# A change to a kernel

A Trainium2 kernel in raw Bass. Each change is traced through the code before it is run; then its result is given, and at the end why.

## The inputs

From the reference program:

~~~python
D_MODEL = 1024
BATCH = 1
SEQ = 256
DEPTH = 2
N_A_LAYERS = DEPTH // 2
N_B_LAYERS = DEPTH - N_A_LAYERS
N_DENSE = (DEPTH + 1) // 2
N_MOE = DEPTH // 2
CONV_K = 31
N_HEADS = 16
HEAD_DIM = D_MODEL // N_HEADS
MOBA_BLOCK = 256
MOBA_TOPK = 3
Q_CHUNK = 32
D_FF = ((8 * D_MODEL // 3 + 255) // 256) * 256
N_EXPERTS = 8
TOP_K_EXPERTS = 2
D_FF_EXPERT = 7 * D_MODEL // 2
ALPHA = (2.0 * DEPTH) ** 0.25
BETA = (8.0 * DEPTH) ** -0.25
LN_EPS = 1e-5
NEG_INF = -1e30
ADA_INIT = 0.5
DEPTH_2 = 1
CHUNK = 64
N_PREV_CHUNKS = 8
BAND = (N_PREV_CHUNKS + 1) * CHUNK
HEAD_DIM_2 = 64
N_HEADS_ATTN = 8
N_HEADS_RWKV = 8
D_ATTN = N_HEADS_ATTN * HEAD_DIM_2
D_RWKV = N_HEADS_RWKV * HEAD_DIM_2
REL_CLIP = 128
DECAY_LORA = 64
AAA_LORA = 64
MV_LORA = 32
GATE_LORA = 160
N_GROUPS = 4
EXPERTS_PER_GROUP = 8
N_EXPERTS_2 = N_GROUPS * EXPERTS_PER_GROUP
TOP_K_IN_GROUP = 2
D_EXPERT = 256
D_PLE = 256
DEEPNORM_ALPHA = (2 * DEPTH_2) ** 0.25
DEEPNORM_BETA = (8 * DEPTH_2) ** -0.25
Q0 = 0
def setup_inputs(seed=0):
    out = dict(first_inputs(seed))
    for name, value in second_inputs(seed + 1).items():
        if name != "x":
            out[name + "_2"] = value
    return out
def setup_inputs(seed=0):
    import zlib
    import numpy as np
    out = dict(_drawn_inputs(seed))
    spreads = {}
    factors = {'ada_b': 3.056,
     'conv_in_b': 4.486,
     'conv_dw_b': 4.397,
     'conv_norm_b': 5.362,
     'conv_out_b': 3.159,
     'kv_ada_b': 4.901,
     'router_b': 2.863,
     'rel_bias_2': 36.92,
     'decay_up_2': 7.658,
     'aaa_base_2': 6.919,
     'k_k_2': 54.183,
     'k_a_2': 8.0,
     'r_k_2': 3.43,
     'gn_g_2': 29.677,
     'gn_b_2': 38.956,
     'router_grp_bias_2': 8.0,
     'router_exp_bias_2': 21.713,
     'w_branch_attn_2': 2.682}
    for name, (base, spread) in spreads.items():
        noise = np.random.default_rng([zlib.crc32(name.encode()), seed]).standard_normal(out[name].shape)
        drawn = base * np.exp(spread * noise) if base else spread * noise
        out[name] = jnp.asarray(drawn.astype(out[name].dtype))
    for name, factor in factors.items():
        out[name] = (out[name] * factor).astype(out[name].dtype)
    return out
~~~

## The kernel

This version passes the check below. Parts that the changes do not touch are left out, as marked.

~~~python
import math
from contextlib import ExitStack
import concourse.bass as bass
from concourse import mybir
F32 = mybir.dt.float32
F32R = mybir.dt.float32r
I32 = mybir.dt.int32
ALU = mybir.AluOpType
ACT = mybir.ActivationFunctionType
AX = mybir.AxisListType.X
P = 128
UNIT = 2048
# ... lines 13 to 18 left out
class Tally:
# ... lines 20 to 22 left out
        self.banks, self.rot, self.occupant = {}, {}, {}
    def sem(self, name):
        if name not in self.sems:
            self.sems[name] = self.ctx.enter_context(self.nc.semaphore(name.replace(" ", "_")))
        return self.sems[name]
    def mark(self, label, sem, value):
        self.marks[label] = (sem, value)
    def at(self, label):
        if label not in self.marks and not self.known:
            return self.sem("stored"), 1
        sem, value = self.marks.get(label) or self.known[label]
        return self.sem(sem), value
class Engine:
    def __init__(self, tally, eng, name):
        self.t, self.eng, self.name = tally, eng, name
        self.stage = "start"
        self.last = None
    def tick(self, label=None):
        name = f"{self.name} {self.stage}"
        self.t.count[name] = self.t.count.get(name, 0) + 1
        self.last = (name, self.t.count[name])
        if label:
            self.t.mark(label, *self.last)
        return self.t.sem(name)
    def own(self):
        return self.t.sem(self.last[0]), self.last[1]
# ... lines 49 to 61 left out
    at, n = {}, 0
# ... lines 63 to 68 left out
        at[name] = n
        n += rows
    return at, n
def block_pair(nc, A, out, known):
    D, S = 1024, A["x"].shape[1]
    KT, TT = D // P, S // P
# ... lines 75 to 87 left out
    def add(key, w, c0, cols=256, kt=KT, split=True, r0=0):
        src = w[r0:r0 + kt * P, c0:c0 + cols].rearrange("(k p) n -> p k n", p=P)
        units.append((key, split, kt, cols, src))
# ... lines 91 to 102 left out
        add(("conv g", j), w, D + 256 * j)
    ada(0, 2, 6)
    for j in range(4):
        add(("ada", 2, j), A["kv_ada_w"], 256 * j, split=False)
    for j in range(4):
        add(("conv_out", j), A["conv_out_w"][0], 256 * j)
    for j in range(4, 8):
        add(("ada", 2, j), A["kv_ada_w"], 256 * j, split=False)
    w13, w2 = A["ffn_w13"][0], A["ffn_w2"][0]
# ... lines 112 to 118 stand in the diff
    for j in range(NP):
        add(("ffn a", j), w13, 256 * j)
        add(("ffn b", j), w13, FF + 256 * j)
        if j:
            down(j - 1)
    down(NP - 1)
    ada(1, 1, 2)
    for j in range(4):
        add(("k", j), A["w_kv"], 256 * j)
# ... lines 128 to 184 left out
    at_unit = {u[0]: n for n, u in enumerate(units)}
# ... lines 186 to 192 left out
    with ExitStack() as ctx:
        T = Tally(nc, ctx, known)
        def sb(name, shape, dt=F32):
            return ctx.enter_context(nc.sbuf_tensor(name, shape, dt))
        raw_at = -(-nc.sbuf_base // 32) * 32
        ring_raw = sb("ring_raw", [P, RAW, UNIT])
        ring_hi = sb("ring_hi", [P, SPLIT, UNIT], F32R)
        ring_lo = sb("ring_lo", [P, SPLIT, UNIT], F32R)
# ... lines 201 to 207 stand in the diff
        GlF = nc.alloc_sbuf_tensor_at("GlF", [P, KT, S], F32, offset=g_at + 4 * KT * S)
        HhF = nc.alloc_sbuf_tensor_at("HhF", [P, KT, S], F32, offset=arena)
        HlF = nc.alloc_sbuf_tensor_at("HlF", [P, KT, S], F32, offset=arena + 4 * KT * S)
        tA, tB, tD, scr, tC = (sb(n, [P, KT, S]) for n in ("tA", "tB", "tD", "scr", "tC"))
        xg_hi = nc.alloc_sbuf_tensor_at("xg_hi", [P, 8, KT, P], F32R, offset=arena)
        xg_lo = nc.alloc_sbuf_tensor_at("xg_lo", [P, 8, KT, P], F32R, offset=arena + 4 * 8 * KT * P)
        cols = sb("cols", [P, KT, NROW])
        mods = sb("mods", [P, NV, KT])
# ... lines 216 to 235 left out
        before = sb("before", [P, P])
# ... lines 237 to 268 left out
        def weights(n):
            key, split, kt, c, _ = units[n]
            if split:
                s = split_before[n] % SPLIT
                return view(ring_hi, s, kt, c), view(ring_lo, s, kt, c)
            return view(ring_raw, n % RAW, kt, c), None
# ... lines 275 to 278 left out
        def take(pe, job, group="A"):
            i = T.rot.get(group, 0)
            T.rot[group] = i + 1
            b = GROUPS[group][i % len(GROUPS[group])]
            if T.occupant.get(b):
                pe.eng.wait_ge(*T.at("ev " + T.occupant[b]))
            T.occupant[b] = job
            T.banks[job] = b
            return bank[b]
        def ps(job):
            return bank[T.known.get("bank", {}).get(job, 0)]
# ... lines 290 to 348 left out
        def split_hi(act, upto):
            while nxt["act"] <= min(upto, len(units) - 1):
# ... lines 351 to 354 left out
                key, split, kt, c, _ = units[n]
# ... lines 356 to 363 left out
        def split_lo(dve, upto):
            while nxt["dve"] <= min(upto, len(units) - 1):
# ... lines 366 to 369 left out
                key, split, kt, c, _ = units[n]
# ... lines 371 to 382 left out
        def attention(pe, name, heads, Q, K, V, between=None):
# ... lines 384 to 405 left out
            def values(j):
# ... lines 407 to 410 left out
                for n in range(2):
                    h = 2 * j + n
                    mm(b[half(h)[1], 0:S], V[:, 0, 64 * h:64 * h + 64], prT[:, h % 3, 0:2 * P], start=True, stop=False,
                       skip_group_check=True)
                for n in range(2):
                    h = 2 * j + n
                    mm(b[half(h)[1], P:S], V[:, 1, 64 * h:64 * h + 64], prT[:, h % 3, 2 * P:3 * P], start=False,
                       stop=True, skip_group_check=True).then_inc(pe.tick(f"mm {name} o {h}"), 1)
# ... lines 419 to 428 left out
        def lora_pe(pe):
            mm = nc.tensor.matmul
            blk = lambda w, j, i: w[:, (2 * j + i) * P:(2 * j + i + 1) * P]
# ... lines 432 to 442 left out
        def gate_lora_pe(pe):
            mm = nc.tensor.matmul
            blk = lambda w, j, i: w[:, (2 * j + i) * P:(2 * j + i + 1) * P]
# ... lines 446 to 457 left out
        def head_sums_pe(pe, name, tile, ready):
            pe.eng.wait_ge(*T.at("head mask"))
            pe.eng.wait_ge(*T.at(ready))
# ... lines 461 to 465 left out
        def rwkv_pe(pe):
# ... lines 467 to 485 left out
            def tok(a):
                cs = slice(a * P, (a + 1) * P)
# ... lines 488 to 490 left out
            def outer(a, name, l, rr):
                cs = slice(a * P, (a + 1) * P)
# ... lines 493 to 552 left out
            def state_p(c):
# ... lines 554 to 556 left out
                for h in range(HEADS2):
                    r, i, _ = of_head(h)
# ... lines 559 to 561 left out
            def state_u(c):
                b0, _ = by_chunk(c)
# ... lines 564 to 573 left out
            def state_s(c):
                b0, _ = by_chunk(c)
# ... lines 576 to 587 left out
            def y_v(a):
# ... lines 589 to 591 left out
                for h in range(HEADS2):
                    mm(out_block(a, h), Vtok[:, a, 64 * h:64 * h + 64], ArkT[a][:, h, :], start=h < 2, stop=False,
                       skip_group_check=True)
            def y_s(c):
                _, t64 = by_chunk(c)
                a = c // 2
                pe.eng.wait_ge(*T.at(f"S {c}"))
                for h in range(HEADS2):
                    r, i, _ = of_head(h)
                    o = ps_y[a][r, i * P + 64 * (c % 2):i * P + 64 * (c % 2) + 64]
                    mm(o, Sc[r, i, :], rt_[r, i, t64], start=False, stop=False,
                       skip_group_check=True).then_inc(pe.tick(f"mm ys {c}"), 1)
            def y_u(a):
# ... lines 605 to 607 left out
                for h in range(HEADS2):
                    last = mm(out_block(a, h), U[:, 64 * h:64 * h + 64], ArbT[a][:, h, :], start=False, stop=True,
                              skip_group_check=True)
# ... lines 611 to 671 left out
        def shift_act(act):
            run = nc.scalar.activation
            act.eng.wait_ge(*T.at("mix 7"))
            run(tB[0:64, 7, :], tB[0:64, 4, :], ACT.Tanh).then_inc(act.tick("tanh w"), 1)
            run(tB[:, 5:7, :], tB[:, 5:7, :], ACT.Sigmoid).then_inc(act.tick("sigmoid g"), 1)
# ... lines 677 to 713 left out
        def rwkv_act(act):
# ... lines 715 to 761 left out
            run(gate_b[:, 0:4, :], gate_raw, ACT.Copy).then_inc(act.tick("gate raw"), 1)
# ... lines 763 to 785 left out
            act.eng.wait_ge(*T.at("gate raw"))
            for j in range(2):
                s = slice(4 * j, 4 * j + 4)
                run(gate_b[:, s, :], gate_b[:, s, :], ACT.Sigmoid).then_inc(act.tick("gate b"), 1)
# ... lines 790 to 795 left out
            for j in range(2):
                act.eng.wait_ge(*T.at(f"y out {j}"))
                s = slice(2 * j, 2 * j + 2)
                run(Hl[:, s, :], yw[:, s, :], ACT.Copy).then_inc(act.tick(f"hi wb {2 * j}"), 1)
# ... lines 800 to 808 left out
        def decay_dve(dve):
# ... lines 810 to 816 left out
            for k in range(4):
                for c in range(4):
                    cs = slice(64 * c, 64 * c + 64)
                    nc.vector.tensor_tensor_scan(uF[:, 256 * k + 64 * c:256 * k + 64 * c + 64],
                                                          ones[:, 0:64], wide[:, k, cs], 0.0, ALU.mult, ALU.add).then_inc(dve.tick(), 1)
# ... lines 822 to 868 left out
        def rwkv_dve(dve):
# ... lines 870 to 957 left out
            def y_lo(j):
                s, l = slice(2 * j, 2 * j + 2), slice(4 + 2 * j, 6 + 2 * j)
                dve.eng.wait_ge(*T.at(f"hi wb {2 * j}"))
                tt(Hl[:, l, :], yw[:, s, :], Hl[:, s, :].bitcast(F32), ALU.subtract).then_inc(dve.tick(f"lo wb {j}"), 1)
# ... lines 962 to 987 left out
        def tok_parts(m, j):
            s = (split_before[m.first] + 2) % SPLIT
            both = [ring[:, s, :].rearrange("p (a d) -> p a d", a=TT) for ring in (ring_hi, ring_lo)]
# ... lines 991 to 1000 left out
        def moe_pe(pe, m, H, counted=None):
# ... lines 1002 to 1065 left out
            def up(n, what, o):
# ... lines 1067 to 1072 left out
                wh, wl = (by_k(w) for w in halves(i))
# ... lines 1074 to 1079 left out
            def turn(n):
# ... lines 1081 to 1086 left out
                last.then_inc(pe.tick(f"mm {nm} turn {n}"), 1)
            def down(n):
# ... lines 1089 to 1097 left out
                for h, c in order:
                    i = m.unit(n, 4 + h)
                    wh, wl = (w.rearrange("p (k n) -> p k n", n=D) for w in halves(i))
                    o, ns = bank[DOWN + c][:, :], slice(512 * c, 512 * c + 512)
                    for k in range(2):
# ... lines 1103 to 1106 left out
                        last = mm(o, mh_hi[:, 2 * h + k, :], wl[:, k, ns], start=False, stop=end,
                                  skip_group_check=True)
                    if c:
                        finish(last, i, f"{nm} down {n}")
                    elif n == m.N - 1 and h:
                        last.then_inc(pe.tick(f"{nm} down half"), 1)
# ... lines 1113 to 1186 left out
        def moe_act(act, m, ahead=None, shifted=None):
# ... lines 1188 to 1193 left out
            def silu(n):
# ... lines 1195 to 1197 left out
                run(gate_act[n % 2], bank[gate_bank(n)][:, :], ACT.Silu).then_inc(act.tick(f"{nm} silu {n}"), 1)
            def turned(n):
                eng.wait_ge(*T.at(f"mm {nm} turn {n}"))
                run(mh_hi, bank[TURN][:, :].rearrange("p (k s) -> p k s", k=4), ACT.Copy)\
                    .then_inc(act.tick(f"{nm} turned_hi {n}"), 1)
            def y_hi(g):
                for c in range(2):
                    eng.wait_ge(*T.at(f"{nm} down half" if g == m.NG - 1 and c == 0 else f"{nm} down {(g + 1) * m.per - 1}"))
# ... lines 1206 to 1215 left out
            for j in range(4):
                act.eng.wait_ge(*T.at(f"mm {nm} tok {j}"))
                dst, _, src = tok_parts(m, j)
# ... lines 1219 to 1262 left out
        def moe_dve(dve, m, z, counted=None):
# ... lines 1264 to 1322 left out
            both = lambda t: t.unsqueeze(1).to_broadcast([P, TT, E])
# ... lines 1324 to 1328 left out
            tt(cum, cb[:, 0:2 * E].rearrange("p (a e) -> p a e", a=TT), both(off), ALU.add).then_inc(dve.tick(), 1)
            dve.eng.wait_ge(*dve.own())
            stt(has, cum, SLOTS - 0.5, sel[:, :, 0:E], ALU.is_lt, ALU.mult).then_inc(dve.tick(), 1)
            tt(slot, cum, both(first_slot[nm][:, :]), ALU.add).then_inc(dve.tick(), 1)
# ... lines 1333 to 1341 left out
            for hf in range(2):
                cs = slice(512 * hf, 512 * hf + 512)
                for a in range(TT):
                    ts(psel[:, a, cs], slots[:, cs], rmax[:, a, 7:8], None, ALU.is_equal).then_inc(dve.tick(), 1)
# ... lines 1346 to 1402 left out
            def hidden(n):
                eng.wait_ge(*T.at(f"{nm} silu {n}"))
                eng.wait_ge(*T.at(f"{nm} up {n} 3"))
                if n >= 2:
                    eng.wait_ge(*T.at(f"mm {nm} turn {n - 2}"))
                g, src = n // m.per, bank[value_bank(n)]
                w = 512 if m.G == 1 else 256
                for e in range(512 // w):
                    cs = slice(e * w, (e + 1) * w)
# ... lines 1412 to 1519 left out
        def rest_dve(dve, m, z, again=None):
# ... lines 1521 to 1524 left out
            with when_full(dve, m):
# ... lines 1526 to 1553 left out
                for k in range(KT):
                    z(k, tC[:, k, :]).then_inc(R("dve"), 1)
# ... lines 1556 to 1576 left out
        def conv_dve(dve, blocks, done, count=None):
            left = [(k, i) for i in range(TAPS) for k in blocks if (k, i) not in done][:count]
            for k, i in left:
# ... lines 1580 to 1582 left out
                else:
                    dve.eng.wait_ge(*done[k, i - 1])
                    ins = nc.vector.scalar_tensor_tensor(tA[:, k, :], uT[:, k, i:i + S],
# ... lines 1586 to 1611 left out
        def softmax_exp(act, name, heads, dst, between=None):
# ... lines 1613 to 1678 left out
        def _(eng):
# ... lines 1680 to 1684 left out
            def load(n):
                _, _, kt, c, src = units[n]
# ... lines 1687 to 1715 left out
            def spread():
                sp.eng.wait_ge(*T.at("m1 done"))
                sp.eng.wait_ge(*T.at("rel ready"))
# ... lines 1719 to 1777 left out
        def _(eng):
# ... lines 1779 to 1848 left out
            eng.tensor_copy(rel[:, 0:P - 1], rel[:, P - 1:P].to_broadcast([HEADS2, P - 1])).then_inc(pool.tick("rel ready"), 1)
# ... lines 1850 to 1868 left out
        def _(eng):
            pe = Engine(T, eng, "pe")
            mm = nc.tensor.matmul
            def ready(n):
                if units[n][1]:
                    pe.eng.wait_ge(T.sem("hi_done"), split_before[n] + 1)
                    pe.eng.wait_ge(T.sem("lo_done"), split_before[n] + 1)
                else:
                    landed(pe, n)
            def unit_end(ins, n, job=None):
                ins.then_inc(T.sem("unit_done"), 1)
                if job:
                    T.mark("mm " + job, "unit_done", done_at(n))
            def columns(key, job, Xh, Xl, fresh=None, group="A"):
                n = at_unit[key]
                kt, c = units[n][2], units[n][3]
                jobs = [job] if c <= 2 * P else [f"{job}.{i}" for i in range(c // (2 * P))]
                banks = [take(pe, i, group) for i in jobs]
                ready(n)
                wh, wl = weights(n)
                for blk in range(c // P):
                    o = banks[blk // 2][:, (blk % 2) * S:(blk % 2 + 1) * S]
                    for k in range(kt):
                        if fresh and blk == 0:
                            pe.eng.wait_ge(*T.at(f"hi {fresh} {k // 2 if fresh == 'convo' else k}"))
                            pe.eng.wait_ge(*T.at(f"lo {fresh} {k if fresh == 'a1 o' else k // 2}"))
                        cs = slice(blk * P, (blk + 1) * P)
                        mm(o, wh[:, k, cs], Xh[:, k, :], start=(k == 0), stop=False)
                        mm(o, wh[:, k, cs], Xl[:, k, :], start=False, stop=False)
                        last = mm(o, wl[:, k, cs], Xh[:, k, :], start=False, stop=(k == kt - 1))
                unit_end(last, n)
                for i in jobs:
                    T.mark("mm " + i, "unit_done", n + 1)
            def columns_by_block(named, Xh, Xl, fresh):
                ns = [at_unit[key] for key, _ in named]
                banks = [take(pe, job) for _, job in named]
                for k in range(KT):
                    pe.eng.wait_ge(*T.at(f"hi {fresh} {k // 2 if fresh == 'convo' else k}"))
                    pe.eng.wait_ge(*T.at(f"lo {fresh} {k // 2}"))
                    for n, b, (_, job) in zip(ns, banks, named):
                        if k == 0:
                            ready(n)
                        wh, wl = weights(n)
                        for blk in range(2):
                            o, cs = b[:, blk * S:(blk + 1) * S], slice(blk * P, (blk + 1) * P)
                            mm(o, wh[:, k, cs], Xh[:, k, :], start=(k == 0 and blk == 0), stop=False,
                               skip_group_check=True)
                            mm(o, wh[:, k, cs], Xl[:, k, :], start=False, stop=False, skip_group_check=True)
                            last = mm(o, wl[:, k, cs], Xh[:, k, :], start=False, stop=(k == KT - 1),
# ... lines 1918 to 1923 stand in the diff
                ready(n)
                wh, wl = weights(n)
                kt, c = units[n][2], units[n][3]
                for t in range(TT):
                    o = b[:, t * c:(t + 1) * c]
                    ts = slice(t * P, (t + 1) * P)
                    for k in range(kt):
                        mm(o, Xh[:, k, ts], wh[:, k, :], start=(k == 0), stop=False)
                        mm(o, Xl[:, k, ts], wh[:, k, :], start=False, stop=False)
                        last = mm(o, Xh[:, k, ts], wl[:, k, :], start=False, stop=(k == kt - 1))
                unit_end(last, n, job)
            to_turn = []
            def adaptive(l, j, turned):
                n = at_unit[("ada", l, j)]
                if j % 2 == 0:
                    take(pe, f"ada {l} {j // 2}")
                b = bank[T.banks[f"ada {l} {j // 2}"]]
                ready(n)
                w, _ = weights(n)
                for k in range(KT):
                    q = 32 * (k % 4)
                    last = mm(b[q:q + 32, (j % 2) * 256:(j % 2) * 256 + 256], cpad[:, k, :], w[:, k, :],
                              start=(k < 4), stop=(k >= 4), skip_group_check=True)
                unit_end(last, n, f"ada {l} {j // 2}" if j % 2 else None)
# ... lines 1948 to 1951 left out
            def turn_row(turned):
# ... lines 1953 to 1958 left out
                last.then_inc(pe.tick(f"mm turn {l} {p}"), 1)
            def transposes(job, pairs, group="A"):
                b = take(pe, job, group)
# ... lines 1962 to 1964 left out
            def keep_busy(n, group="A"):
# ... lines 1966 to 1968 left out
                for _ in range(n):
                    mm(bank[b][:, 0:P], ident[:, :], means[:, :], start=True, stop=True)
            pe.keep_busy = keep_busy
            def ln_stats(name, z, before=0, behind=0, order=range(KT), between=None, summed=False):
# ... lines 1973 to 1975 left out
                b = take(pe, "ln " + name)
                if summed:
                    pe.eng.wait_ge(*T.at(f"sum {name} 2"))
                    for k in range(2):
                        mm(b[:, 0:S], means[:, :], tC[:, k, :], start=(k == 0), stop=False)
# ... lines 1981 to 1990 left out
                b = take(pe, "lv " + name)
# ... lines 1992 to 2022 left out
            def conv_a_0(b, blk, k0):
                wh, wl = weights(at_unit["conv a", 0])
                o, cs = b[:, blk * S:(blk + 1) * S], slice(blk * P, (blk + 1) * P)
# ... lines 2026 to 2042 left out
            for j in range(4):
                if j:
                    columns(("conv a", j), f"conv a {j}", Hh, Hl)
                columns(("conv g", j), f"conv g {j}", Hh, Hl)
            b2 = take(pe, "turn rest", "B")
            rest = lambda l, p: b2[:, 4 * (p - 4):4 * (p - 4) + 4]
            for what, which in conv_order:
# ... lines 2050 to 2052 left out
                if what == "swap":
                    k = which
                    pe.eng.wait_ge(*T.at(f"ev dx {k}"))
                    mm(dw[:, 0:S], perm[:, :], swapped, start=False, stop=True, skip_group_check=True)\
# ... lines 2057 to 2059 left out
                if i == 0:
                    dw, dx = take(pe, f"dw {k}", "C"), take(pe, f"dx {k}", "C")
                    pe.eng.wait_ge(*T.at(f"ev conv a {k // 2}"))
                for tap in (i, i + 1):
# ... lines 2064 to 2066 left out
                    for r in range(2):
                        rows = slice(64 * r, 64 * r + 64)
                        at = rows if tap == i else slice(64 - 64 * r, 128 - 64 * r)
                        last = mm((dw if tap == i else dx)[at, 0:S], diag[k, tap][rows, :], uT[rows, k, tap:tap + S],
                                  start=(i == 0), stop=(tap + 2 > last_tap(k)), skip_group_check=True)
# ... lines 2072 to 2078 left out
            for j in range(4):
                if j:
                    columns(("conv_out", j), f"out0 {j}", Gh, Gl)
                else:
                    columns_by_block([(("conv_out", 0), "out0 0")], Gh, Gl, "convo")
                    b3 = take(pe, "turn kv", "B")
                    for _ in range(2):
# ... lines 2086 to 2089 left out
            pe.stage = "ffn"
            acc = []
            late = list(range(4))
            def turned(l, p):
                if p % 2 == 0:
                    take(pe, f"turn {l} {p // 2}", "C" if p == 10 else "A")
                return bank[T.banks[f"turn {l} {p // 2}"]][:, 4 * (p % 2):4 * (p % 2) + 4]
            def ffn_down(j):
                n = at_unit[("ffn2", j)]
                if j == 0:
                    acc.extend(take(pe, f"ffn acc {i}", "D") for i in range(4))
                pe.eng.wait_ge(*T.at(f"fh {j}"))
                pe.eng.wait_ge(*T.at(f"fl {j}"))
                ready(n)
                wh, wl = weights(n)
                for cb in range(KT):
                    cs = slice(cb * P, (cb + 1) * P)
                    o = acc[cb // 2][:, (cb % 2) * S:(cb % 2 + 1) * S]
                    for k in range(2):
                        g = 2 * (j % 4) + k
                        first = j == 0 and cb % 2 == 0 and k == 0
                        end = j == NP - 1 and k == 1
                        mm(o, wh[:, k, cs], Gh[:, g, :], start=first, stop=False, skip_group_check=True)
                        mm(o, wh[:, k, cs], Gl[:, g, :], start=False, stop=False, skip_group_check=True)
# ... lines 2114 to 2134 stand in the diff
            ln_stats("ln1", tA, between=lambda: adaptive(1, 6, None))
            adaptive(1, 7, None)
            turn_row(turned)
            turn_row(turned)
            keep_busy(8)
            pe.stage = "attn"
            columns_by_block([(("k", j), f"k {j}") for j in range(2)], Hh, Hl, "kv")
            for j in range(2, 4):
                columns(("k", j), f"k {j}", Hh, Hl)
            for j in range(4):
                rows_of(("v", j), f"v {j}", Hh, Hl)
            pe.eng.wait_ge(*T.at("Gh q"))
            pe.eng.wait_ge(*T.at("Gl q"))
            for j in range(4):
                columns(("q", j), f"q {j}", Gh, Gl)
# ... lines 2150 to 2154 left out
            attention(pe, "a1", HEADS, tD, tB, tC[:, :, :].rearrange("p (a k) t -> p a (k t)", a=TT), between)
            for j in range(4):
                columns(("wo", j), f"wo {j}", Hh, Hl, None if j else "a1 o")
# ... lines 2158 to 2169 left out
            columns_by_block([(("rw", j), f"rw {j}") for j in range(2)], Hh, Hl, "b2")
            for j in range(2, 8):
                columns(("rw", j), f"rw {j}", Hh, Hl)
            for j in range(2):
                rows_of(("v2", j), f"v2 {j}", Hh, Hl)
            lora_pe(pe)
            columns(("q2", 0), "q2 0", Hh, Hl)
            gate_lora_pe(pe)
            columns(("q2", 1), "q2 1", Hh, Hl)
            head_sums_pe(pe, "ss", norms, "k squared")
            for j in range(2):
                columns(("k2", j), f"k2 {j}", Hh, Hl)
            columns(("ga", 0), "ga 0", Hh, Hl)
            head_sums_pe(pe, "rk", wide, "r k")
            for j in range(1, 4):
                columns(("ga", j), f"ga {j}", Hh, Hl)
            def gate_unit(i):
                if i % 2 == 0 and i < 8:
                    columns(("gb", i // 2), f"gb {i // 2}", Hh, Hl)
# ... lines 2189 to 2192 left out
            for j in range(2):
                columns(("wa", j), f"wa {j}", Gh[:, 0:4, :], Gh[:, 4:8, :])
            for j in range(2):
                columns(("wb", j), f"wb {j}", Hl[:, 0:4, :], Hl[:, 4:8, :], None if j else "wb", "D")
            keep_busy(18)
            pe.eng.wait_ge(*T.at("Hh mix"))
            pe.eng.wait_ge(*T.at("Hl mix"))
            for j in range(4):
                columns(("w_out", j), f"w_out {j}", Hh, Gl)
# ... lines 2202 to 2208 left out
            def projected(i):
# ... lines 2210 to 2212 left out
                wh, wl = weights(n)
                for blk in (2 * i, 2 * i + 1):
                    o, cs = b[:, (blk % 2) * S:(blk % 2 + 1) * S], slice(blk * P, (blk + 1) * P)
# ... lines 2216 to 2239 left out
        def _(eng):
# ... lines 2241 to 2267 left out
            def row_out(l, p, ahead=2):
# ... lines 2269 to 2271 left out
                if n >= 3:
                    act.eng.wait_ge(*T.at("mm turn %d %d" % pairs[n - 3]))
# ... lines 2274 to 2277 left out
            run(cpad[:, :, 0], ps("ccol")[:, 0:KT], ACT.Silu).then_inc(act.tick("ev ccol"), 1)
# ... lines 2279 to 2336 left out
            for j in range(4):
                split_hi(act, at_unit[("conv g", j)] + 2)
                act.eng.wait_ge(*T.at(f"mm conv g {j}"))
                for b in range(2):
                    k = 2 * j + b
                    run(tC[:, k, :], ps(f"conv g {j}")[:, b * S:(b + 1) * S], ACT.Sigmoid,
                                 bias=col("conv_in_b", k, 1)).then_inc(act.tick(f"ev conv g {j}"), 1)
                T.mark(f"gate {j}", *act.last)
# ... lines 2345 to 2347 left out
            for j in range(4):
                act.eng.wait_ge(*T.at(f"normed conv {j}"))
                for k in (2 * j, 2 * j + 1):
                    run(tD[:, k, :], tA[:, k, :], ACT.Silu, bias=col("conv_norm_b", k),
# ... lines 2352 to 2358 left out
            def gated(l, v, key, job, bias=None):
                for j in range(4):
                    split_hi(act, at_unit[(key, j)] + 2)
                    if key == "wo" and j == 3:
# ... lines 2363 to 2365 left out
                    for b in range(2):
                        k = 2 * j + b
                        run(tB[:, k, :], ps(f"{job} {j}")[:, b * S:(b + 1) * S], ACT.Identity,
# ... lines 2369 to 2372 left out
            split_hi(act, at_unit[("ffn b", 0)])
            ln("ln0")
            affine_hi("ffnin", "ln0", Hh, range(0, 4))
            row_out(2, 2, 0)
            affine_hi("ffnin", "ln0", Hh, range(4, 6))
            row_out(2, 3, 0)
            affine_hi("ffnin", "ln0", Hh, range(6, KT))
            act.stage = "ffn"
            late = list(range(4))
# ... lines 2382 to 2400 stand in the diff
                                row_out(1, i // 2)
            split_hi(act, at_unit[("k", 1)])
            for i in range(4):
                act.eng.wait_ge(*T.at(f"ffn down {NP - 1}"))
                act.eng.wait_ge(*T.at("mods 0 5"))
                for b in range(2):
                    k = 2 * i + b
                    run(tB[:, k, :], ps(f"ffn acc {i}")[:, b * S:(b + 1) * S], ACT.Identity,
                                 scale=mod(0, 5, k)).then_inc(act.tick(f"ev ffn acc {i}"), 1)
                T.mark(f"gated ffn {i}", *act.last)
# ... lines 2411 to 2420 left out
            for j in range(4):
# ... lines 2422 to 2425 left out
                run(tB[:, 2 * j:2 * j + 2, :], ps(f"k {j}")[:, :].rearrange("p (k t) -> p k t", k=2),
                             ACT.Copy).then_inc(act.tick(f"ev k {j}"), 1)
                T.mark(f"a1 kT {j}", *act.last)
            V = tC[:, :, :].rearrange("p (a k) t -> p a (k t)", a=TT)
# ... lines 2430 to 2485 left out
            for key, dst, sc in (("q2", Q2, 0.125), ("k2", K2, 1.0)):
                for j in range(2):
                    split_hi(act, at_unit[(key, j)] + 2)
                    act.eng.wait_ge(*T.at(f"mm {key} {j}"))
                    run(dst[:, 2 * j:2 * j + 2, :],
                                 ps(f"{key} {j}")[:, :].rearrange("p (k t) -> p k t", k=2), ACT.Copy, scale=sc).then_inc(act.tick(f"ev {key} {j}"), 1)
# ... lines 2492 to 2562 left out
        def _(eng):
# ... lines 2564 to 2639 left out
            def sum_of_blocks(name, j):
                dve.eng.wait_ge(*dve.own())
                tt(tC[:, 0:2, :], tA[:, 0:2, :] if j == 1 else tC[:, 0:2, :], tA[:, 2 * j:2 * j + 2, :], ALU.add)\
                    .then_inc(dve.tick(f"sum {name} {j}"), 1)
            def residual(name, job, key, l=None):
                for j in range(4):
# ... lines 2646 to 2650 left out
                    for k in (2 * j, 2 * j + 1):
                        stt(tA[:, k, :], xT[:, k, :], ALPHA, tB[:, k, :], ALU.mult, ALU.add).then_inc(dve.tick(f"z {name} {k}"), 1)
# ... lines 2653 to 2663 left out
            def biased(job, vectors):
                for i, (l, v) in enumerate(vectors):
                    dve.eng.wait_ge(*T.at(f"mm turn {l} {2 * v + 1}"))
                for i, (l, v) in enumerate(vectors):
                    row = ROW["ada_b"] + VEC(l, v) if l < 2 else ROW["kv_ada_b"] + v
                    tt(mods[:, VEC(l, v), :], ps(job)[:, 8 * i:8 * i + 8], cols[:, :, row], ALU.add)\
                        .then_inc(dve.tick("ev " + job), 1)
                for l, v in vectors:
                    T.mark(f"mods {l} {v}", *dve.last)
            def first_half(h):
                for v in range(2):
                    dve.eng.wait_ge(*T.at(f"mm turn 0 {2 * v + h}"))
                for v in range(2):
                    s = slice(4 * h, 4 * h + 4)
                    tt(mods[:, VEC(0, v), s], ps(f"turn first {h}")[:, 4 * v:4 * v + 4],
                       cols[:, s, ROW["ada_b"] + VEC(0, v)], ALU.add).then_inc(dve.tick(f"ev turn first {h}"), 1)
# ... lines 2680 to 2682 left out
            for j in range(4):
# ... lines 2684 to 2690 left out
                s = slice(2 * j, 2 * j + 2)
                dve.eng.wait_ge(*T.at(f"hi conv {2 * j + 1}"))
                dve.eng.wait_ge(*dve.own())
                tt(Hl[:, s, :], tD[:, s, :], Hh[:, s, :].bitcast(F32), ALU.subtract).then_inc(dve.tick(f"lo conv {j}"), 1)
                if j == 1:
                    split_lo(dve, at_unit[("conv a", 0)])
            T.mark("Hl conv", *dve.last)
            done = {}
            for j in range(4):
                split_lo(dve, at_unit[("conv g", j)] + 2)
                dve.eng.wait_ge(*T.at(f"mm conv a {j}"))
                dve.eng.wait_ge(*T.at(f"gate {j}"))
                dve.eng.wait_ge(*T.at("u padded"))
                for b in range(2):
                    k = 2 * j + b
                    stt(uT[:, k, PAD:PAD + S], ps(f"conv a {j}")[:, b * S:(b + 1) * S],
                                 col("conv_in_b", k), tC[:, k, :], ALU.add, ALU.mult).then_inc(dve.tick(f"ev conv a {j}"), 1)
# ... lines 2708 to 2714 left out
            def in_conv_norm():
                split_lo(dve, at_unit[("conv_out", 0)])
                biased("turn rest", [(0, v) for v in range(2, 6)])
# ... lines 2718 to 2721 left out
            dve.eng.wait_ge(*T.at("mods 0 2"))
            tt(gb[:, :], cols[:, :, ROW["conv_out_b"]], mods[:, VEC(0, 2), :], ALU.mult).then_inc(dve.tick("gb"), 1)
            fold_in("ffnin")
            residual("ln0", "out0", "conv_out")
            ln("ln0", None, lambda: split_lo(dve, at_unit[("ffn b", 0)]), ("ffnin", tD, Hl, Hh))
            T.mark("Hl ffn", *dve.last)
            biased("turn kv", [(2, 0), (2, 1)])
            affine("ln_g", "ln_b", 0)
            dve.stage = "ffn"
            for j in range(NP + 1):
                if j < NP:
# ... lines 2733 to 2746 stand in the diff
                                ALU.subtract).then_inc(dve.tick(f"fl {j}"), 1)
            split_lo(dve, at_unit[("k", 1)])
            fold_in("kv")
            residual("ln1", "ffn", None)
            ln("ln1", low=("kv", tD, Hl, Hh))
            dve.stage = "attn"
            T.mark("Hl kv", *dve.last)
            biased("turn 1 1", [(1, 1)])
# ... lines 2755 to 2758 left out
            affine_lo("q", tB, Gl, Gh, range(0, 3))
            split_lo(dve, at_unit[("k", 3)])
            affine_lo("q", tB, Gl, Gh, range(3, 4))
# ... lines 2762 to 2764 left out
            for key in ("k", "v", "q"):
                for j in range(4):
                    split_lo(dve, at_unit[(key, j)] + (2 if key == "q" and j == 3 else 2))
            def between(i):
                if i >= 5 and (i - 5) % 4 == 0 and i <= 13:
                    v = 2 + (i - 5) // 4
                    biased(f"turn 1 {v}", [(1, v)])
                if i == 18:
                    split_lo(dve, at_unit[("wo", 0)])
            softmax_rest(dve, "a1", HEADS, lambda h, c0, w: (alibi[:, c0:c0 + w], 2.0 ** (-8.0 * (h + 1) / HEADS)), Hl, Hh, between)
            T.mark("Hl wo", *dve.last)
# ... lines 2776 to 2792 left out
            moe_dve(dve, m1, z_of_m1, lambda: biased("turn 1 5", [(1, 5)]))
# ... lines 2794 to 2796 left out
            ln("ln4", low=("b2", xT, Hl, Hh))
            T.mark("Hl b2", *dve.last)
# ... lines 2799 to 2801 left out
            for j in range(8):
# ... lines 2803 to 2807 left out
                d = (tA if j < 4 else tB)[:, k:k + w, :]
                tt(d, u[:, :, PAD - 1:PAD - 1 + S], u[:, :, PAD:PAD + S], ALU.subtract).then_inc(dve.tick(), 1)
                dve.eng.wait_ge(*dve.own())
                for i in range(w):
                    blk = 2 * j + i
                    mu = (col("tok_mix_2", blk) if blk < 8 else col("tok_mix_2", blk - 8, 1) if blk < 14
# ... lines 2814 to 2848 left out
            dve.eng.wait_ge(*T.at("gate a"))
# ... lines 2850 to 2857 left out
            dve.eng.wait_ge(*T.at("gate b"))
            for j in range(2):
                split_lo(dve, at_unit[("wb", j)] + 2)
                for i in range(2):
# ... lines 2862 to 2866 left out
                    tt(tC[:, k:k + 2, :], tC[:, k:k + 2, :], MA[:, k:k + 2, :], ALU.add).then_inc(dve.tick(f"f mix {2 * j + i}"), 1)
# ... lines 2868 to 2894 left out
            for j in range(4):
                split_lo(dve, at_unit[("pg", j)] + 2)
                dve.eng.wait_ge(*T.at(f"gate p {j}"))
# ... lines 2898 to 2902 left out
                for k in (2 * j, 2 * j + 1):
                    stt(tA[:, k, :], xT[:, k, :], ALPHA2, tB[:, k, :], ALU.mult, ALU.add).then_inc(dve.tick(f"z ln7 {k}"), 1)
# ... lines 2905 to 2915 left out
def kernel(**inputs):
# ... lines 2917 to 2928 left out
    _, known = program({})
    nc, _ = program(known)
    r = _run(nc, [arrays], core_ids=[0])
    return r.results[0]["out_0"]
~~~

## The check

Each version is built for the chip and then run in the instruction-level simulator with its race detector on. The run must end, and the outputs must be finite and agree with the reference within bounds. A version can fail by a data race, a semaphore race, a deadlock, NaN or inf, wrong values, a read of memory that it has not written, or a refusal by the build. The simulator fills memory that was never written with NaN and refuses most reads of bytes that still belong to an earlier tile.

## Change 1, to the kernel above

~~~diff
--- before.py
+++ after.py
@@ -112,7 +112,7 @@
     late = [("ada", 1, j) for j in range(4)]
     def down(j):
         add(("ffn2", j), w2, 0, D, 2, r0=256 * j)
-        for _ in range(3):
+        for _ in range(4):
             if late:
                 key = late.pop(0)
                 add(key, A["ada_w"][1], 256 * key[2], split=False)
@@ -201,7 +201,8 @@
         bank = [ctx.enter_context(nc.psum_tensor(f"bank{i}", [P, 512], F32)) for i in range(8)]
         xT = sb("xT", [P, KT, S])
         arena = nc.sbuf_base
-        Hh, Hl = sb("Hh", [P, KT, S], F32R), sb("Hl", [P, KT, S], F32R)
+        Hboth = sb("Hboth", [P, 2, KT, S], F32R)
+        Hh, Hl = Hboth[:, 0, :, :], Hboth[:, 1, :, :]
         g_at = nc.sbuf_base
         Gh, Gl = sb("Gh", [P, KT, S], F32R), sb("Gl", [P, KT, S], F32R)
         GhF = nc.alloc_sbuf_tensor_at("GhF", [P, KT, S], F32, offset=g_at)
@@ -1918,6 +1919,21 @@
                                       skip_group_check=True)
                         if k == KT - 1:
                             unit_end(last, n, job)
+            def stacked(key, job):
+                n = at_unit[key]
+                banks = [take(pe, f"{job}.{blk}") for blk in range(2)]
+                ready(n)
+                wh, wl = weights(n)
+                for blk in range(2):
+                    o, cs = banks[blk], slice(blk * P, (blk + 1) * P)
+                    both = o[:, :].rearrange("p (i t) -> p i t", i=2)
+                    for k in range(KT):
+                        mm(both, wh[:, k, cs], Hboth[:, :, k, :], start=(k == 0), stop=False, skip_group_check=True)
+                        last = mm(o[:, 0:S], wl[:, k, cs], Hh[:, k, :], start=False, stop=(k == KT - 1),
+                                  skip_group_check=True)
+                    if blk == 0:
+                        last.then_inc(pe.tick(f"mm {job}.0"), 1)
+                unit_end(last, n, f"{job}.1")
             def rows_of(key, job, Xh, Xl):
                 n = at_unit[key]
                 b = take(pe, job)
@@ -2114,21 +2130,23 @@
                         last = mm(o, wl[:, k, cs], Gh[:, g, :], start=False, stop=end, skip_group_check=True)
                 unit_end(last, n)
                 T.mark(f"ffn down {j}", "unit_done", n + 1)
-                for _ in range(3):
+                for _ in range(4):
                     if late:
                         adaptive(1, late.pop(0), turned)
                         if not late:
                             turn_row(turned)
             for j in range(NP):
                 if j:
-                    columns(("ffn a", j), f"ffn a {j}", Hh, Hl)
+                    stacked(("ffn a", j), f"ffn a {j}")
                 else:
                     columns_by_block([(("ffn a", 0), "ffn a 0")], Hh, Hl, "ffnin")
                     for _ in range(2):
                         turn_row(lambda l, p: b3[:, 4 * p:4 * p + 4])
-                columns(("ffn b", j), f"ffn b {j}", Hh, Hl)
                 if j:
+                    stacked(("ffn b", j), f"ffn b {j}")
                     ffn_down(j - 1)
+                else:
+                    columns(("ffn b", j), f"ffn b {j}", Hh, Hl)
             ffn_down(NP - 1)
             adaptive(1, 4, None)
             adaptive(1, 5, None)
@@ -2382,19 +2400,22 @@
             for j in range(NP + 1):
                 if j < NP:
                     split_hi(act, at_unit[("ffn b", j)] + 2)
-                    act.eng.wait_ge(*T.at(f"mm ffn a {j}"))
-                    if j >= 4:
-                        act.eng.wait_ge(*T.at(f"fh {j - 4}"))
-                        act.eng.wait_ge(*T.at(f"fl {j - 4}"))
-                    run(tB[:, 2 * (j % 4):2 * (j % 4) + 2, :],
-                                 ps(f"ffn a {j}")[:, :].rearrange("p (k t) -> p k t", k=2), ACT.Silu).then_inc(act.tick(f"ev ffn a {j}"), 1)
+                    g = 2 * (j % 4)
+                    if j:
+                        act.eng.wait_ge(*T.at(f"sum ffn a {j}"))
+                        run(tB[:, g:g + 2, :], tB[:, g:g + 2, :], ACT.Silu).then_inc(act.tick(f"gate ffn {j}"), 1)
+                    else:
+                        act.eng.wait_ge(*T.at(f"mm ffn a {j}"))
+                        run(tB[:, g:g + 2, :], ps(f"ffn a {j}")[:, :].rearrange("p (k t) -> p k t", k=2), ACT.Silu)\
+                            .then_inc(act.tick(f"ev ffn a {j}"), 1)
+                        T.mark(f"gate ffn {j}", *act.last)
                     act.eng.wait_ge(*T.at(f"f ffn {j}"))
                     if j >= 4:
                         act.eng.wait_ge(*T.at(f"ffn down {j - 4}"))
                     g = 2 * (j % 4)
                     run(Gh[:, g:g + 2, :], tC[:, g:g + 2, :], ACT.Copy).then_inc(act.tick(f"fh {j}"), 1)
                 if j:
-                    for _ in range(3):
+                    for _ in range(4):
                         if late:
                             i = late.pop(0)
                             if i % 2:
@@ -2733,14 +2754,28 @@
                     split_lo(dve, at_unit[("ffn b", j)] + 2)
                     if j == 3:
                         biased("turn 1 0", [(1, 0)])
-                    dve.eng.wait_ge(*T.at(f"mm ffn b {j}"))
-                    dve.eng.wait_ge(*T.at(f"ev ffn a {j}"))
-                    if j >= 4:
-                        dve.eng.wait_ge(*T.at(f"fh {j - 4}"))
-                        dve.eng.wait_ge(*T.at(f"ffn down {j - 4}"))
                     g = 2 * (j % 4)
-                    tt(tC[:, g:g + 2, :], tB[:, g:g + 2, :],
-                                ps(f"ffn b {j}")[:, :].rearrange("p (k t) -> p k t", k=2), ALU.mult).then_inc(dve.tick(f"ev ffn b {j}"), 1)
+                    def sums(job, dst):
+                        for i in range(2):
+                            b = ps(f"{job}.{i}")
+                            dve.eng.wait_ge(*T.at(f"mm {job}.{i}"))
+                            nc.vector.tensor_copy(dst[:, g + i, :], b[:, 0:S]).then_inc(dve.tick(), 1)
+                            dve.eng.wait_ge(*dve.own())
+                            tt(dst[:, g + i, :], dst[:, g + i, :], b[:, S:2 * S], ALU.add)\
+                                .then_inc(dve.tick(f"ev {job}.{i}"), 1)
+                            T.mark(f"sum {job}", *dve.last)
+                    if j:
+                        sums(f"ffn a {j}", tB)
+                        sums(f"ffn b {j}", tC)
+                        dve.eng.wait_ge(*T.at(f"gate ffn {j}"))
+                        dve.eng.wait_ge(*dve.own())
+                        tt(tC[:, g:g + 2, :], tB[:, g:g + 2, :], tC[:, g:g + 2, :], ALU.mult).then_inc(dve.tick(), 1)
+                    else:
+                        dve.eng.wait_ge(*T.at(f"mm ffn b {j}"))
+                        dve.eng.wait_ge(*T.at(f"gate ffn {j}"))
+                        tt(tC[:, g:g + 2, :], tB[:, g:g + 2, :],
+                           ps(f"ffn b {j}")[:, :].rearrange("p (k t) -> p k t", k=2), ALU.mult)\
+                            .then_inc(dve.tick(f"ev ffn b {j}"), 1)
                     T.mark(f"f ffn {j}", *dve.last)
                     dve.eng.wait_ge(*T.at(f"fh {j}"))
                     tt(Gl[:, g:g + 2, :], tC[:, g:g + 2, :], Gh[:, g:g + 2, :].bitcast(F32),
~~~

### Trace

1. The diff, hunk by hunk.
   - `down(j)`: up to four ("ada", 1, j) units follow a ("ffn2", j) unit, formerly three.
   - `Hboth` [P, 2, KT, S] F32R replaces `Hh` and `Hl`, which become views of it.
   - `stacked(key, job)` is new on PE: two banks per unit, jobs `{job}.0` and `{job}.1`, moving operand `Hboth[:, :, k, :]`.
   - PE ffn loop: `range(4)`; `stacked` for `ffn a j` and `ffn b j` when j > 0.
   - ACT ffn loop: for j > 0, Silu in place on `tB` after `sum ffn a j`, ticking `gate ffn j`; the `fh`/`fl` waits for j-4 go; `range(4)`.
   - DVE ffn loop: `sums` copies one bank half, adds the other, and ticks `ev {job}.{i}`; the multiply now reads `tB` and `tC`; the waits on `fh j-4` and `ffn down j-4` go.

2. Unit order. `late` holds j = 0..3. Formerly `down(0)` placed 0, 1, 2 and `down(1)` placed 3. Now `down(0)` places all four. PE `ffn_down(0)` and the ACT loop at j = 1 also drain four, so the three lists agree with each other.

3. `Hboth` layout. 2·8·256·4 = 16384 bytes per partition, equal to two tiles of 8192. `HhF` sits at `arena` and `HlF` at `arena + 4 * KT * S` = +8192, the start of `Hboth[:, 1]`. The overlays still match, and the total does not grow.

4. Is the stacked matmul legal? The moving operand is [128, 2, 256], which is 512 columns, and the output is 512 fp32, exactly one bank. PE reads SBUF and writes PSUM. The k = 0 `start` clears the bank's bits and writes all 512 columns; later products accumulate, with wl·Hh on columns 0:256. Each `blk` has its own bank, so no second start clears a live group. The sum of both halves is wh·Hh + wl·Hh + wh·Hl, as before.

5. Do the removed waits leave a hazard on `tB` or `tC` at j = 4, where g = 0 again?
   - `tC[0:2]` is rewritten by DVE. ACT read it in `fh 0`, and DVE passed `dve.eng.wait_ge(*T.at(f"fh {j}"))` at j = 0.
   - `tB[0:2]` was last written by ACT in `gate ffn 0`, which DVE waited on; its reader was DVE's own earlier multiply, `f ffn 0`, which ACT waits on before `fh 0`, and DVE waits on `fh 0`.
   - `Gl` at j = 4 needs `ffn down 0`. ACT waits on that before `fh 4`, and DVE waits on `fh 4` before writing `Gl`. The ordering holds.

6. DVE operands. `tensor_copy` takes one PSUM input; the add takes one SBUF and one PSUM input; `dve.own()` separates copy from add. The multiply waits on `gate ffn j` and on DVE's own last tick. ACT waits on `sum ffn a j`, marked last at i = 1, so both `tB` columns are ready.

7. Labels. `take` waits on `"ev " + occupant`. For `ffn a 1.0` that is `ev ffn a 1.0`, which `sums` ticks. `ffn a 0` and `ffn b 0` keep their own ticks. Every new name has a producer.

8. How many banks does group "A" have? The `GROUPS` line is left out, but the printed code bounds it. There are 8 banks. `acc.extend(take(pe, f"ffn acc {i}", "D") for i in range(4))` needs four distinct banks, since `ev ffn acc` comes only after `ffn down {NP - 1}`. They stay occupied for the rest of the ffn loop, while "A" rotates repeatedly. An accumulator bank inside "A" would already hang the passing version. So "A" has at most four distinct banks during the ffn.

9. PE takes in "A", counting from k with four banks.
   - j = 0: a0 = k, b0 = k+1.
   - j = 1: a1.0 = k+2, a1.1 = k+3, b1.0 = k+4 (waits `ev ffn a 0`), b1.1 = k+5 (waits `ev ffn b 0`). ACT and DVE supply these at j = 0.
   - After `ffn_down(0)`: `ada 1 0` = k+6, `ada 1 1` = k+7, and `turn 1 0`, taken by `turned(1, 0)` at p = 0. The call inside `adaptive` is in left-out lines, but `if not late: turn_row(turned)` now fires here, so p = 0 is turned no later than this point. Put it at k+8; if it came before `ada 1 1`, it would be k+7.
   - j = 2: a2.0 = k+9, a2.1 = k+10, b2.0 = k+11, b2.1 = k+12.

10. Who frees the bank of `turn 1 0`? Take k+12 is four after k+8, the same bank, so PE waits on `ev turn 1 0` before any matmul of `ffn b 2`, because both takes precede them in `stacked`. With `turn 1 0` at k+7 the same wait falls on b2.0; fewer banks bring it earlier. The only tick of that label is `biased("turn 1 0", [(1, 0)])`, under `if j == 3:` on DVE.

11. Can DVE reach j = 3 first? At j = 2 it runs `sums(f"ffn b {j}", tC)`, which waits on `mm ffn b 2.0` and `mm ffn b 2.1`. Those ticks come from the `stacked` call that PE cannot start. DVE is FIFO and the `biased` call stands after them. PE waits for DVE's j = 3, and DVE waits for PE's j = 2: a closed cycle.

12. Did the old order have it? `turn 1 0` was completed after `ffn_down(1)`, with its last ada unit there, and one bank was taken per unit. If taken then, a3, b3, a4 and b4 follow, so reuse fell on b4, by which time DVE's j = 3 start could run. The move by one trip and the doubled takes together close the cycle.

13. Step 9's ACT side: `row_out(1, 0)` and `row_out(1, 1)` run at j = 1 after `fh 1`, whose inputs come from PE work already issued. The turns themselves therefore complete; only the later reuse blocks.

14. Weighing. Data hazards, operands, layout and labels close. The cycle of steps 10 and 11 rests on semaphore waits and fixed queue order, so it does not depend on timing. The forecast is a deadlock in the ffn at j = 2, PE on `ev turn 1 0` against DVE on the `ffn b 2` matmuls.

Verdict before the run: it deadlocks (chance of passing: 5 in 100).

### Result

The version deadlocked.

~~~text
DeadlockException: Deadlock detected!
simulate(): machine quiescent with 22 timeline(s) still parked — deadlock:
  core 0 I-18443: parked on SemWait { wait: SyncWait { sync_type: semaphore, id: 142, ant_name: Some("dve_ffn"), wait_mode: sem_ge_imm, wait_value: Some(21), wait_reg: None }, receive_overhead_ns: 8 }
  core 0 I-21857: parked on SemWait { wait: SyncWait { sync_type: semaphore, id: 140, ant_name: Some("pe_ffn"), wait_mode: sem_ge_imm, wait_value: Some(8), wait_reg: None }, receive_overhead_ns: 7 }
  core 0 I-2658: parked on SemWait { wait: SyncWait { sync_type: semaphore, id: 112, ant_name: Some("dve_attn"), wait_mode: sem_ge_imm, wait_value: Some(131), wait_reg: None }, receive_overhead_ns: 35 }
[cut]
~~~

## Trying a fix

Steps 10 and 11 found this fault. Of the uncut message, `pe_ffn` 8 fits DVE's wait on `mm ffn b 2.0`, and `dve_ffn` 21 is `f ffn 2`, ACT's wait. PE's own line is cut. `ev turn 1 0` must come before DVE's j = 2 sums.

~~~diff
--- before.py
+++ after.py
@@ -2753,5 +2753,5 @@
                 if j < NP:
                     split_lo(dve, at_unit[("ffn b", j)] + 2)
-                    if j == 3:
+                    if j == 2:
                         biased("turn 1 0", [(1, 0)])
                     g = 2 * (j % 4)
~~~

DVE now frees the bank of `turn 1 0` before its j = 2 sums. The turns it awaits come at the end of `ffn_down(0)` on PE and need no later work of ACT or DVE than that of j = 1, so no cycle is left there. The failed run already passed `split_lo` at j = 2, so that call does not block. The remaining risk is a second fault in later trips or in left-out readers of the ffn labels, which the early stop hid. Chance of passing: 85 in 100.

The patched version passed the check.

The pass confirms that freeing the bank one trip earlier cures the cycle with the change kept whole; no chip ran it. "must come before DVE's j = 2 sums" is too strong: before the `ffn b 2` sums is enough. That `split_lo` was passed, what the turns need and whose waits the values are rest partly on left-out lines.

## Why change 1 failed

The rule comes from the code: an instruction that frees a bank must not stand, on its own engine, behind a wait for work that cannot start until that bank is free. Before the change, one take per unit and the later `turn 1 0` likely put the reuse at `ffn b 4`, after DVE could reach `if j == 3:`. These are plain semaphore waits in each engine's order, so a chip would hang too (not run).

The trace in hindsight. The forecast was right and by the real cause. Steps 10 and 11 decided it. Step 8 inferred the size of group "A" from code around a left-out `GROUPS` line, and step 9 guessed where `turn 1 0` is taken, since part of `adaptive` is not printed; the conclusion held for both positions it tried. The patched version keeps the layout, stacked matmuls and dropped waits of steps 3 to 6, and its pass settles those doubts for the simulator.

To carry over. When a change takes more PSUM banks per trip or moves a job to an earlier trip, recount the bank rotation and check that the instruction freeing each reused bank stands, on its own engine, before anything that needs the blocked work.
